# A change to a kernel

A Trainium2 kernel in Tile for eight cores. Each change is traced through the code before it is run; then its result is given, and at the end why.

## The reference

~~~python
import math
import jax, jax.numpy as jnp
from jax import lax
import numpy as np
D_MODEL = 1024
BATCH = 1
SEQ = 2048
DEPTH = 1
D_CONV = 512
CONV_K = 3
N_HEADS = 8
HEAD_DIM = 64
D_ATTN = N_HEADS * HEAD_DIM
N_IDX_HEADS = 8
IDX_DIM = 64
TOPK_MAX = 256
Q_BLOCK = 128
N_BUCKETS = 32
MAX_EXACT = 16
MAX_DISTANCE = 128
D_FF = -(-8 * D_MODEL // (3 * 256)) * 256
EPS = 1e-6
PROJ_SIZES = (
    D_CONV, D_CONV, D_CONV,
    D_ATTN, HEAD_DIM, HEAD_DIM,
    N_IDX_HEADS * IDX_DIM, IDX_DIM,
    N_IDX_HEADS,
    D_MODEL, D_MODEL,
)
N_PROJ = int(sum(PROJ_SIZES))
PROJ_SPLITS = [int(v) for v in np.cumsum(PROJ_SIZES)[:-1]]
kernel_name = "hybrid_shortconv_dsa_gated_block"
def rms_norm(x, g):
    xf = x.astype(jnp.float32)
    y = xf * lax.rsqrt(jnp.mean(xf * xf, axis=-1, keepdims=True) + EPS)
    return (y * g.astype(jnp.float32)).astype(x.dtype)
def rel_bucket(dist):
    n = jnp.maximum(dist, 0)
    large = MAX_EXACT + (jnp.log(jnp.maximum(n, 1).astype(jnp.float32) / MAX_EXACT)
                         / math.log(MAX_DISTANCE / MAX_EXACT)
                         * (N_BUCKETS - MAX_EXACT)).astype(jnp.int32)
    large = jnp.minimum(large, N_BUCKETS - 1)
    return jnp.where(n < MAX_EXACT, n, large)
def short_conv_mixer(gate_b, gate_c, x_a, conv_w):
    u = gate_c * x_a
    rhs = conv_w[:, None, :].astype(u.dtype)
    y = lax.conv_general_dilated(u, rhs, window_strides=(1,), padding=[(CONV_K - 1, 0)],
                                 dimension_numbers=("NWC", "WIO", "NWC"),
                                 feature_group_count=D_CONV)
    return gate_b * y
def dsa_attention(q, k, v, iq, ik, iw, rel_bias):
    bsz, seq_len = q.shape[0], q.shape[1]
    k_top = min(TOPK_MAX, seq_len // 4)
    n_blk = seq_len // Q_BLOCK
    iw = iw * (N_IDX_HEADS ** -0.5 * IDX_DIM ** -0.5)
    s_pos = jnp.arange(seq_len, dtype=jnp.int32)
    t_blocks = s_pos.reshape(n_blk, Q_BLOCK)
    def to_blocks(a):
        return jnp.moveaxis(a.reshape(bsz, n_blk, Q_BLOCK, *a.shape[2:]), 1, 0)
    gather = jax.vmap(lambda arr, ind: arr[ind])
    def block_fn(args):
        q_b, iq_b, iw_b, t_b = args
        dots = jnp.einsum("bthd,bsd->bths", iq_b, ik)
        score = jnp.einsum("bth,bths->bts", iw_b, jax.nn.relu(dots)).astype(jnp.float32)
        causal = s_pos[None, :] <= t_b[:, None]
        score = jnp.where(causal[None], score, -jnp.inf)
        _, idx = lax.top_k(score, k_top)
        valid = idx <= t_b[None, :, None]
        k_sel = gather(k, idx)
        v_sel = gather(v, idx)
        logits = jnp.einsum("bthd,btkd->bhtk", q_b, k_sel).astype(jnp.float32) * (HEAD_DIM ** -0.5)
        bias = rel_bias[rel_bucket(t_b[None, :, None] - idx)]
        logits = logits + jnp.moveaxis(bias, -1, 1).astype(jnp.float32)
        logits = jnp.where(valid[:, None], logits, -jnp.inf)
        p = jax.nn.softmax(logits, axis=-1).astype(v.dtype)
        o = jnp.einsum("bhtk,btkd->bthd", p, v_sel)
        return o.reshape(bsz, Q_BLOCK, D_ATTN)
    out = lax.map(block_fn, (to_blocks(q), to_blocks(iq), to_blocks(iw), t_blocks))
    return jnp.moveaxis(out, 0, 1).reshape(bsz, seq_len, D_ATTN)
def setup_float32(seed: int = 0) -> dict:
    key = jax.random.key(0)
    ks = jax.random.split(key, 16)
    f32 = jnp.float32
    nrm = lambda k, shape, scale: jax.random.normal(k, shape, f32) * scale
    return {
        "x": nrm(ks[0], (BATCH, SEQ, D_MODEL), 1.0),
        "g_mix": 1.0 + nrm(ks[1], (DEPTH, D_MODEL), 0.02),
        "w_in": nrm(ks[2], (DEPTH, D_MODEL, N_PROJ), D_MODEL ** -0.5),
        "b_gate": nrm(ks[3], (DEPTH, 2 * D_MODEL), 0.02),
        "conv_w": nrm(ks[4], (DEPTH, CONV_K, D_CONV), CONV_K ** -0.5),
        "w_branch_a": nrm(ks[5], (DEPTH, D_CONV, D_MODEL), D_CONV ** -0.5),
        "w_branch_b": nrm(ks[6], (DEPTH, D_ATTN, D_MODEL), D_ATTN ** -0.5),
        "w_out": nrm(ks[7], (DEPTH, D_MODEL, D_MODEL), D_MODEL ** -0.5),
        "rel_bias": nrm(ks[8], (N_BUCKETS, N_HEADS), 0.5),
        "g_ffn": 1.0 + nrm(ks[9], (DEPTH, D_MODEL), 0.02),
        "w_ffn_gate": nrm(ks[10], (DEPTH, D_MODEL, D_FF), D_MODEL ** -0.5),
        "w_ffn_up": nrm(ks[11], (DEPTH, D_MODEL, D_FF), D_MODEL ** -0.5),
        "w_ffn_down": nrm(ks[12], (DEPTH, D_FF, D_MODEL), D_FF ** -0.5),
        "g_final": 1.0 + nrm(ks[13], (D_MODEL,), 0.02),
    }
def reference_float32(x, g_mix, w_in, b_gate, conv_w, w_branch_a, w_branch_b, w_out, rel_bias,
              g_ffn, w_ffn_gate, w_ffn_up, w_ffn_down, g_final):
    bsz, seq_len, _ = x.shape
    for layer in range(DEPTH):
        h = rms_norm(x, g_mix[layer])
        proj = h @ w_in[layer]
        (c_b, c_c, c_x, q, k, v, iq, ik, iw, g_a, g_b) = jnp.split(proj, PROJ_SPLITS, axis=-1)
        y_a = short_conv_mixer(c_b, c_c, c_x, conv_w[layer]) @ w_branch_a[layer]
        attn = dsa_attention(q.reshape(bsz, seq_len, N_HEADS, HEAD_DIM), k, v,
                             iq.reshape(bsz, seq_len, N_IDX_HEADS, IDX_DIM), ik, iw, rel_bias)
        y_b = attn @ w_branch_b[layer]
        gates = jax.nn.sigmoid(jnp.concatenate([g_a, g_b], axis=-1) + b_gate[layer])
        merged = gates[..., :D_MODEL] * y_a + gates[..., D_MODEL:] * y_b
        x = x + merged @ w_out[layer]
        h2 = rms_norm(x, g_ffn[layer])
        x = x + (jax.nn.silu(h2 @ w_ffn_gate[layer]) * (h2 @ w_ffn_up[layer])) @ w_ffn_down[layer]
    return rms_norm(x, g_final)
_drawn_inputs = setup_float32
def setup_float32(seed=0):
    import zlib
    import numpy as np
    out = dict(_drawn_inputs(seed))
    spreads = {}
    factors = {'b_gate': 8.0, 'rel_bias': 3.096, 'g_ffn': 4.255, 'g_final': 2.743}
    for name, (base, spread) in spreads.items():
        noise = np.random.default_rng([zlib.crc32(name.encode()), seed]).standard_normal(out[name].shape)
        drawn = base * np.exp(spread * noise) if base else spread * noise
        out[name] = __import__('jax').numpy.asarray(drawn.astype(out[name].dtype))
    for name, factor in factors.items():
        out[name] = (out[name] * factor).astype(out[name].dtype)
    return out
def setup_inputs():
    return {k: jnp.asarray(v).astype(jnp.bfloat16) for k, v in setup_float32(0).items()}
def reference(**inputs):
    out = reference_float32(**{k: v.astype(jnp.float32) for k, v in inputs.items()})
    return jax.tree.map(lambda v: v.astype(jnp.bfloat16), out)
~~~

## The kernel

This version passes the check below. Parts that the changes do not touch are left out, as marked.

~~~python
import math
from contextlib import ExitStack
import numpy as np
import ml_dtypes
import concourse.bass as bass
from concourse import mybir
from concourse.libnrt import PhysicalAddress, get_dma_mask_from_physical, logical_to_physical_core_id
BF = mybir.dt.bfloat16
F32 = mybir.dt.float32
F16 = mybir.dt.float16
ALU = mybir.AluOpType
AF = mybir.ActivationFunctionType
AX = mybir.AxisListType
S, D, H, DFF, TOPK = 2048, 1024, 8, 2816, 256
NFB = DFF // 128
EPS = 1e-6
BIG = 1e30
N_ITER = (9, 10)
SAFE = 60.0
GROUPS = [list(range(8))]
def input_shard_spec():
    return {}
def _bucket(n):
    n = np.maximum(n, 0)
    with np.errstate(divide="ignore"):
        large = 16 + (
            np.log(np.maximum(n, 1).astype(np.float32) / np.float32(16))
            / np.float32(math.log(8.0))
            * np.float32(16)
        ).astype(np.int32)
    return np.where(n < 16, n, np.minimum(large, 31))
# ... lines 32 to 60 left out
    def phys(r):
        return logical_to_physical_core_id(arm.logical - arm.logical % 8 + r, arm.node_id_4 & 1, trn_type="TRN2")
# ... lines 63 to 74 left out
def kernel(tc, ins, outs):
    nc = tc.nc
    V, A, G, PE, SP = nc.vector, nc.scalar, nc.gpsimd, nc.tensor, nc.sync
# ... lines 78 to 91 left out
    ET = mybir.EngineType
    with ExitStack() as st:
# ... lines 94 to 101 left out
        def cst(shape, dt, name, **kw):
            return const.tile(shape, dt, name=name, **kw)
        def at(shape, dt, name, **kw):
            return att.tile(shape, dt, name=name, **kw)
        def small(name, n=1):
            return const.tile([128, n], F32, name=name)
        def pacc(shape=(128, 512), dt=F32):
            return acc.tile(list(shape), dt, name="acc", tag="acc")
        def pbig():
            return big.tile([128, 1024], F32, name="big", tag="big")
        def wload(src, c, n, after=None, late=False):
            if late:
                t = ffp.tile([128, c, n], BF, name="wf", tag="wf", bufs=4)
            else:
                t = wp.tile([128, c, n], BF, name="w", tag="w")
            d = SP.dma_start(out=t[:], in_=src)
            if after is not None:
                tc.add_manual_dep(d.ins, after.ins.name, mybir.DependencyInfo(mybir.DependencyClass.Sync, mybir.DependencyReason.DATA), reason="send first")
            return t
# ... lines 121 to 142 left out
        A.dma_start(out=grow[:], in_=ins["g_mix"][0:1, :])
        A.dma_start(out=ctab[:], in_=id_d[:, :])
        SP.dma_start(out=xh[0:2, :], in_=x[bass.ds((pid * 16 + 2046) % 2048, 2), :])
        A.dma_start(out=xh[2:32, :], in_=xb[bass.ds((pid * 16 + 126) // 128, 15), bass.ds((pid * 16 + 126) % 128, 2), :])
        for lo, hi in ((640, 712), (0, 128), (128, 640)):
            SP.dma_start(out=w_kvi[:, :, lo:hi], in_=w_in[:, :, 2048 + lo : 2048 + hi])
        w_q = wload(w_in[:, :, 1536:2048], 8, 512)
        SP.dma_start(out=tok[1][:], in_=tok_d[bass.ds(pid * 256 + 128, 128), :])
# ... lines 151 to 162 left out
        def warmup(n):
            for _ in range(n):
                ps = pacc()
                PE.matmul(ps[:], warm[:, 0:128], warm[:], start=True, stop=True)
        warmup(8)
        V.memset(mhalf[:], -0.5)
        V.memset(phalf[:], 0.5)
        V.memset(ones[:], 1.0)
        G.iota(iota8[:], pattern=[[1, 8]], base=0, channel_multiplier=0, allow_small_or_imprecise_dtypes=True)
        vw = at([128, 16, 65], BF, "vw")
        V.memset(vw[:, :, 64:65], 1.0)
        wsum = at([128, 2, 1152], BF, "wsum")
        G.memset(wsum[:], 0.0)
        iota = at([128, 1024], F16, "iota", tag="T5")
        G.iota(iota[:], pattern=[[1, 1024]], base=0, channel_multiplier=0, allow_small_or_imprecise_dtypes=True)
        past, tri = at([128, 1024], BF, "past"), at([128, 1024], BF, "tri")
        def rms(src, gb, dst, p, tag, sq="A", halves=1):
            ss, rs = small(f"ss{tag}"), small(f"rs{tag}")
            if sq == "A":
                A.activation(dst, src, AF.Square, accum_out=ss[:p, :])
            else:
                V.scalar_tensor_tensor(dst, src, 1.0, src, ALU.mult, ALU.mult, accum_out=ss[:p, :])
            V.tensor_scalar(ss[:p, :], ss[:p, :], 1.0 / D, EPS, ALU.mult, ALU.add)
            G.tensor_tensor(rs[:p, :], ss[:p, :], mhalf[:p, :], ALU.pow)
            def scale(k):
                n = D // halves
                sl = slice(n * k, n * k + n)
                V.scalar_tensor_tensor(dst[:, sl], src[:, sl], rs[:p, :], gb[:p, sl], ALU.mult, ALU.mult)
# ... lines 191 to 195 left out
        def transposed(src, dst, copies, idle=0):
            for k in range(2):
                tp = pacc([128, 4, 128], BF)
                for c in range(4):
                    PE.transpose(tp[:, c, :], src[:, 512 * k + 128 * c : 512 * k + 128 * c + 128], ident)
                warmup(idle)
                copies[k](dst[:, 4 * k : 4 * k + 4], tp[:].rearrange("p c (g t) -> p c g t", t=16) if len(dst.shape) == 4 else tp[:])
        every = at([64, 8, 3, 256], BF, "every", tag="T0")
        cc_cm = tc.collective(replica_groups=GROUPS, shared_outs=[every[:]], sems=1)
        cc = cc_cm.__enter__()
        gmix = pbig()
        for k in range(2):
            PE.matmul(gmix[:, 512 * k : 512 * k + 512], ones1, grow[:, 512 * k : 512 * k + 512], start=True, stop=True)
        warmup(6)
        pm0, pm0b, pm1, rm = small("pm0"), small("pm0b"), small("pm1"), small("rm", 2)
        sq = at([128, 512], BF, "sq", tag="on1")
        A.activation(hs[0][:, 0:512], xs[0][:, 0:512], AF.Square, scale=1 / 32, accum_out=pm0[:])
        V.scalar_tensor_tensor(sq[:], xs[0][:, 512:D], 1.0 / D, xs[0][:, 512:D], ALU.mult, ALU.mult, accum_out=pm0b[:])
        A.activation(hs[1][:], xs[1][:], AF.Square, scale=1 / 32, accum_out=pm1[:])
        V.tensor_scalar(pm0[:], pm0[:], pm0b[:], EPS, ALU.add, ALU.add)
        G.tensor_tensor(rm[:, 0:1], pm0[:], mhalf[:], ALU.pow)
        def scaled(s, k):
            sl = slice(512 * k, 512 * k + 512)
            V.scalar_tensor_tensor(hs[s][:, sl], xs[s][:, sl], rm[:, s : s + 1], gmix[:, sl], ALU.mult, ALU.mult)
        scaled(0, 0)
        V.tensor_scalar(pm1[:], pm1[:], EPS, None, ALU.add)
        G.tensor_tensor(rm[:, 1:2], pm1[:], mhalf[:], ALU.pow)
        scaled(0, 1), scaled(1, 0), scaled(1, 1)
        transposed(hs[0], hTg[:, :, 0:8, 2:18], (A.copy, A.copy), 2)
        transposed(hs[1], hTg[:, :, 8:16, 2:18], (A.copy, V.tensor_copy), 1)
        sch = rms(xh[:], gmix, hh[:], 32, "mh")
        def mm_cols(ps, wt, lo, n, halo=False):
            if not halo:
                ps = ps.rearrange("n (g t) -> n g t", t=16)
            for c in range(8):
                PE.matmul(ps, wt[:, c, lo : lo + n], hT[:, c, :] if halo else hTg[:, c, :, 2:18], start=c == 0, stop=c == 7)
        mine = at([64, 3, 256], BF, "mine")
        iwT = at([8, 256], BF, "iwT")
        ps = pacc([72, 256])
        mm_cols(ps[:], w_kvi, 640, 72)
        A.copy(mine[:, 1, :], ps[0:64, :])
        V.tensor_copy(iwT[:], ps[64:72, :])
        ps = pacc([128, 256])
        mm_cols(ps[:], w_kvi, 0, 128)
        A.copy(mine[:, 0, :], ps[0:64, :])
        last = V.tensor_copy(mine[:, 2, :], ps[64:128, :])
        sch(0)
        cc.remote_dma_broadcast_einops(
            every[:].rearrange("p r i t -> p r (i t)"), mine[:].rearrange("p i t -> p (i t)"),
            remote_sem=cc.sems[0], repeat="R p f -> S p R f")
        cc.wait_inc(cc.sems[0], 16, acquire=[every[:]])
        cc_cm.__exit__(None, None, None)
        w_g = [wload(w_in[:, :, 2760:3272], 8, 512, after=last)]
        w_cx = wload(w_in[:, :, 1024:1536], 8, 512)
        w_cc = wload(w_in[:, :, 512:1024], 8, 512)
        w_cb = wload(w_in[:, :, 0:512], 8, 512)
        w_g += [wload(w_in[:, :, 2760 + 512 * i : 3272 + 512 * i], 8, 512) for i in range(1, 4)]
        SP.dma_start(out=gffn[:], in_=ins["g_ffn"][0].partition_broadcast(128))
        w_a = wload(wa_d, 4, 1024)
        w_b = wload(wb_d, 4, 1024)
        w_o = [wload(wo_d[:, :, 512 * i : 512 * i + 512], 8, 512) for i in range(2)]
        iqG = at([64, 16, 8, 16], BF, "iqG")
        qT = at([128, 4, 256], BF, "qT")
        rdiff = cst([128, 8], F32, "rdiff")
        rhi = cst([128, 8], BF, "rhi")
        for b in range(4):
            ps = pacc([128, 256])
            mm_cols(ps[:], w_kvi, 128 + 128 * b, 128)
            for par in range(2):
                (V.tensor_copy if par else A.copy)(iqG[:, :, 2 * b + par, :], ps[64 * par : 64 * par + 64, :].rearrange("p (g t) -> p g t", t=16))
        tp = pacc([128, 8, 32], BF)
        for c in range(8):
            PE.transpose(tp[:, c, :], hh[:, 128 * c : 128 * c + 128], ctab[0:32, 0:32])
        V.tensor_copy(hTg[:, :, :, 0:2], tp[:].rearrange("p c (g t) -> p c g t", t=2))
        ps = pacc([128, 2, 8, 16])
        PE.matmul(ps[:].rearrange("p s g t -> p (s g t)"), headrow, iwT[:], start=True, stop=True)
        for s in range(2):
            V.tensor_tensor(wsum[:, s].rearrange("p (g x) -> p g x", x=144)[:, :, 0:16], ps[:, s], own16[:, None, :].broadcast_to([128, 8, 16]), ALU.mult)
        def q_unit(b):
            ps = pacc([128, 256])
            mm_cols(ps[:], w_q, 128 * b, 128)
            A.mul(qT[:, b, :], ps[:], 0.125)
        for b in range(3):
            q_unit(b)
        biasT = at([128, 2, 4, 32], BF, "biasT")
        def bias_unit():
            ps = pacc([128, 2, 4, 4, 8])
            for j in range(2):
                for g in range(4):
                    o = 128 * (1 - j) + 12 - 4 * g
                    PE.matmul(ps[:, j, g], oh[:, o : o + 128], bd[:].rearrange("p i h -> p (i h)"), start=j == 0 and g == 0, stop=True, skip_group_check=True)
            for par in range(2):
                for j in range(2):
                    V.tensor_copy(biasT[:, par, :, 16 * j : 16 * j + 16], ps[:, j].rearrange("p g i h -> p h (g i)")[:, par::2])
        pT = cst([128, 28], F32, "pT")
        pTh = cst([128, 16], F32, "pTh")
        yaT = cst([128, 4, 256], BF, "yaT")
        cv = {}
        def conv_part(b, k):
            halo = k < 2
            ps = pacc([128, 288 if halo else 256])
            mm_cols(ps[:], (w_cx, w_cc, w_cb)[k], 128 * b, 128, halo=halo)
            t = const.tile([128, 288], F32, name=f"cv{k}", tag=f"cv{k}", bufs=1 if k == 2 else 2)
            A.copy(t[:, : 288 if halo else 256], ps[:])
            cv[k] = t
            if k == 1:
                u = cv[0]
                uv = u[:].rearrange("p (g t) -> p g t", t=18)
                y = const.tile([128, 16, 16], F32, name="y", tag="y", bufs=1)
                cv["y"] = y
                G.tensor_tensor(u[:], u[:], t[:], ALU.mult)
                def tap(d):
                    return pT[:, 4 * d + b : 4 * d + b + 1, None].broadcast_to([128, 16, 16])
                G.tensor_tensor(y[:], uv[:, :, 0:16], tap(0), ALU.mult)
                tv = t[:, 0:256].rearrange("p (g t) -> p g t", t=16)
                for d in (1, 2):
                    G.tensor_tensor(tv, uv[:, :, d : 16 + d], tap(d), ALU.mult)
                    G.tensor_tensor(y[:], y[:], tv, ALU.add)
            if k == 2:
                G.tensor_tensor(yaT[:, b, :], t[:, 0:256], cv["y"][:].rearrange("p g t -> p (g t)"), ALU.mult)
        ev = every[:].rearrange("p r i (b t) -> p i b r t", t=16)
        wins = [at([128 - 64 * i, 2048], BF, f"win{i}") for i in range(2)]
        wv = at([64, 2048], BF, "wv", tag="T4")
        def spread(dst, lo, i, s, eng):
            o = dst[lo : lo + 64, 1024 * s : 1024 * s + 1024].rearrange("p (b r t) -> p b r t", r=8, t=16)
            eng(o, ev[:, i, 8 * s : 8 * s + 8])
        sqq = cst([128, 1024], BF, "sqq", tag="mt")
        sqk = cst([128, 2048], BF, "sqk", tag="xr0")
        bmax, nmax, lim, prod, flag = small("bmax"), small("nmax", 2), small("lim"), small("prod", 4), small("flag")
        nmb, okb = cst([128, 2], BF, "nmb"), cst([1, 1], BF, "okb")
        unsafe = cst([1, 1], mybir.dt.int32, "unsafe")
        def squares():
            G.tensor_tensor(sqq[:], qT[:].rearrange("p h t -> p (h t)"), qT[:].rearrange("p h t -> p (h t)"), ALU.mult)
            G.tensor_tensor(sqk[:], wins[0][:], wins[0][:], ALU.mult)
        def norms():
            ps = big.tile([128, 24], F32, name="big", tag="big")
            for c in range(24):
                src = sqq[:, 128 * c : 128 * c + 128] if c < 8 else sqk[:, 128 * c - 1024 : 128 * c - 896]
                PE.matmul(ps[:, c : c + 1], src, ones[:, 0:1], start=True, stop=True, skip_group_check=True)
            V.tensor_reduce(nmb[:, 0:1], ps[:, 0:8], AX.X, ALU.max)
            V.tensor_reduce(nmb[:, 1:2], ps[:, 8:24], AX.X, ALU.max)
        def bias_bound():
            bd2 = cst([128, 32, 8], F32, "bd2", tag="on")
            V.tensor_tensor(bd2[:], relb[:], r31[:, None, :].broadcast_to([128, 32, 8]), ALU.subtract)
            V.tensor_reduce(bmax[:], bd2[:].rearrange("p b h -> p (b h)"), AX.X, ALU.max, apply_absolute_value=True)
            V.tensor_scalar(lim[:], bmax[:], -1.0, SAFE, ALU.mult, ALU.add)
            V.tensor_scalar(lim[:], lim[:], 0.0, None, ALU.max)
            V.tensor_tensor(lim[:], lim[:], lim[:], ALU.mult)
        def safety():
            ps = big.tile([1, 2, 128], BF, name="big", tag="big")
            for k in range(2):
                PE.transpose(ps[:, k, :], nmb[:, k : k + 1], ident)
            yield
            V.tensor_reduce(prod[0:1, 0:2], ps[:], AX.X, ALU.max)
            V.scalar_tensor_tensor(prod[0:1, 2:3], prod[0:1, 0:1], 0.5, prod[0:1, 1:2], ALU.mult, ALU.mult)
            V.tensor_tensor(okb[:], prod[0:1, 2:3], lim[0:1, :], ALU.is_lt)
            yield
            pf = big.tile([128, 1], F32, name="big", tag="big")
            PE.matmul(pf[:], ones1, okb[:], start=True, stop=True)
            yield
            V.tensor_scalar(unsafe[:], okb[:], -1.0, 1.0, ALU.mult, ALU.add)
            V.tensor_copy(flag[:], pf[:])
            yield
        class Sl:
            pass
        sl = [Sl(), Sl()]
        for s in range(2):
            o = sl[s]
            o.W = 1024 * (s + 1)
            o.ng = o.W // 512
            o.raw = at([128, o.W], F32, f"raw{s}", tag=("T3", "T6")[s])
            o.st6 = at([128, o.ng, 6], F32, f"st6{s}")
            for n in ("mu", "e2", "sd", "nlo", "wd", "sa", "sb", "y", "ny", "nz", "dd", "hi", "chi", "thr"):
                setattr(o, n, small(f"{n}{s}"))
            o.mv, o.v8 = small(f"mv{s}", 2), small(f"v8{s}", 8)
            o.cn, o.c2 = small(f"cn{s}", N_ITER[s]), small(f"c2{s}", N_ITER[s])
        need = small("need")
        for o in sl:
            V.memset(o.y[:], 0.5)
            V.memset(o.ny[:], -0.5 + 2.0**-22)
        V.memset(need[:], sl[0].W - 2 * TOPK + 0.5)
        def scores(s, relu_dve, extra=None):
            o = sl[s]
            q = 2 * s
            items = [[(q, 7, 512, 0), (q, 6, 512, 512)], [(q, 5, 512, 0), (q, 4, 512, 512)],
                      [(q, 3, 512, 0), (q, 2, 384, 512), (q, 0, 128, 896)],
                      [(q, 1, 256, 0), (q + 1, 7, 512, 512), (q + 1, 5, 256, 256)],
                      [(q + 1, 6, 384, 0), (q + 1, 4, 128, 384)]]
            items += [[(q, g, 512, 0), (q, g - 1, 512, 512)] for q in range(2 * s) for g in (7, 5, 3, 1)]
            if s == 0:
                assert TOPK == 256
                items = items[:2] + [[(0, 3, 512, 0), (0, 2, 384, 512), (1, 4, 128, 896)], [(1, 7, 512, 0), (1, 5, 256, 512)], [(1, 6, 384, 0)]]
            n = len(items)
            lasts = {}
            for i, it in enumerate(items):
                for k, (q, g, w, at_) in enumerate(it):
                    lasts[q] = (i, k)
            rts, scs = {}, {}
            def dots(i):
                d = pbig()
                w_ = 0
                for q, g, w, a in items[i]:
                    PE.matmul(d[:, a : a + w], iqG[:, 8 * s + g].rearrange("p h t -> p (h t)"),
                              wins[1][0:64, 512 * q : 512 * q + w], start=True, stop=True, skip_group_check=True)
                    w_ = max(w_, a + w)
                r = att.tile([128, 1024], BF, name="r", tag="r", bufs=6)
                if relu_dve(i):
                    V.tensor_scalar(r[:, 0:w_], d[:, 0:w_], 0.0, None, ALU.max)
                else:
                    A.activation(r[:, 0:w_], d[:, 0:w_], AF.Relu)
                rts[i] = r
            def sums(i):
                r = rts.pop(i)
                done = []
                for k, (q, g, w, a) in enumerate(items[i]):
                    new = q not in scs
                    if new:
                        scs[q] = pacc()
                    last = lasts[q] == (i, k)
                    PE.matmul(scs[q][:, 0:w], wsum[:, s, 128 * g : 128 * g + 128], r[:, a : a + w], start=new, stop=last, skip_group_check=True)
                    if last:
                        done.append(q)
                if s:
                    for q in done:
                        stats(q)
                    ready.extend(done)
            def stats(q):
                z = 512 * (q - 2 * s)
                if z >= 0:
                    V.tensor_tensor(scs[q][:], scs[q][:], past[:, z : z + 512], ALU.mult)
                V.bn_stats(o.st6[:, q, :], scs[q][:])
            o.stats = stats
            def masked(g):
                sc = scs.pop(g)
                q = 512 * (g - o.ng + 2)
                r = o.raw[:, 512 * g : 512 * g + 512]
                A.copy(r, sc[:])
                if q >= 0:
                    G.tensor_tensor(r, r, tri[:, q : q + 512], ALU.add)
            ready, held = [], []
            for i in range(0, n, 2):
                dots(i)
                if i + 1 < n:
                    dots(i + 1)
                if i >= 2:
                    sums(i - 2), sums(i - 1)
                for g in held:
                    masked(g)
                held, ready[:] = list(ready), []
                if extra and i in extra:
                    extra[i]()
            for i in range((n - 1) // 2 * 2, n):
                sums(i)
            for g in held:
                masked(g)
            def fin():
                if s:
                    for g in list(scs):
                        masked(g)
                    return
                new_s16(0)
                for g in list(scs):
                    sc = scs.pop(g)
                    h = slice(512 * g, 512 * g + 512)
                    PE.matmul(sc[:], ident, tri[:, h], start=False, stop=True, skip_group_check=True)
                    A.activation(o.s16[:, h], sc[:], AF.Relu, bias=o.sb[:], scale=o.sa[:])
                    A.activation(o.raw[:, h], sc[:], AF.Identity, bias=o.nlo[:])
            return fin
        def bracket(s):
            o, tk = sl[s], tok[s]
            mv, mu, e2, sd = o.mv, o.mu, o.e2, o.sd
            V.bn_aggr(mv[:], o.st6[:].rearrange("p g s -> p (g s)"))
            V.tensor_scalar(mu[:], mv[:, 0:1], tk[:, 0:1], None, ALU.mult)
            V.scalar_tensor_tensor(e2[:], mv[:, 0:1], mv[:, 0:1], mv[:, 1:2], ALU.mult, ALU.add)
            V.tensor_tensor(sd[:], mu[:], mu[:], ALU.mult)
            V.scalar_tensor_tensor(e2[:], e2[:], tk[:, 0:1], sd[:], ALU.mult, ALU.subtract)
            V.tensor_scalar(e2[:], e2[:], 0.0, None, ALU.max)
# ... lines 473 to 475 left out
            def rest():
                V.scalar_tensor_tensor(o.nlo[:], sd[:], tk[:, 1:2], mu[:], ALU.mult, ALU.subtract)
                V.tensor_scalar(o.wd[:], o.wd[:], sd[:], tk[:, 4:5], ALU.mult, ALU.add)
                V.reciprocal(o.sa[:], o.wd[:])
                V.tensor_tensor(o.sb[:], o.nlo[:], o.sa[:], ALU.mult)
            return rest
        def new_s16(s):
            o = sl[s]
            o.s16 = at([128, o.W], F16, f"s16{s}", tag=("TL2", "TL1")[s])
            o.j = at([128, o.W], F16, f"j16{s}", tag=("T5", "T0")[s])
        def normalized():
            o, n = sl[1], 1024
            new_s16(1)
            A.activation(o.s16[:, 0:n], o.raw[:, 0:n], AF.Relu, bias=o.sb[:], scale=o.sa[:])
            V.tensor_scalar(o.raw[:, n:], o.raw[:, n:], o.nlo[:], 0.0, ALU.add, ALU.max)
            V.tensor_scalar(o.s16[:, n:], o.raw[:, n:], o.sa[:], None, ALU.mult)
        def clamped():
            o = sl[1]
            A.activation(o.raw[:, 0:1024], o.raw[:, 0:1024], AF.Relu, bias=o.nlo[:])
        def search(s, *its, mid=()):
            o = sl[s]
            mid = list(mid)
            for i in its:
                V.tensor_scalar(o.j[:], o.s16[:], o.y[:], 0.0, ALU.is_ge, ALU.add, accum_out=o.cn[:, i : i + 1])
                if mid and i == its[-1]:
                    mid.pop(0)()
                V.tensor_scalar(o.dd[:], o.cn[:, i : i + 1], float(TOPK), 0.5, ALU.is_ge, ALU.subtract)
                V.scalar_tensor_tensor(o.y[:], o.dd[:], 2.0 ** -(i + 1), o.y[:], ALU.mult, ALU.add)
        def search0(*its):
            o = sl[0]
            for i in its:
                y, z = ((o.ny, o.nz), (o.nz, o.ny))[i % 2]
                A.activation(o.j[:], o.s16[:], AF.Sign, bias=y[:], accum_out=o.cn[:, i : i + 1])
                A.activation(o.dd[:], o.cn[:, i : i + 1], AF.Sign, bias=need[:])
                A.activation(z[:], o.dd[:], AF.Identity, bias=y[:], scale=-(2.0 ** -(i + 2)))
        def to_dve(n):
            o = sl[0]
            V.tensor_scalar(o.y[:], (o.ny, o.nz)[n % 2][:], -1.0, None, ALU.mult)
            V.tensor_scalar(o.cn[:, 0:n], o.cn[:, 0:n], 0.5, float(o.W // 2), ALU.mult, ALU.add)
# ... lines 515 to 532 left out
        def flip_mask(s, q, eng):
            o = sl[s]
            if q == 0:
                o.mT = at([128, o.W // 128, 128], BF, f"mT{s}", tag=("T8", "T4")[s])
            ps = pacc([128, 8, 128], BF)
            for g in range(8):
                PE.transpose(ps[:, g, :], o.sel[:, 1024 * q + 128 * g : 1024 * q + 128 * g + 128], ident)
            eng(o.mT[:, 8 * q : 8 * q + 8, :], ps[:])
        gate = cst([128, 16, 256], BF, "gate")
        mg = cst([128, 8, 256], BF, "mg")
        def gate_unit(b):
            ps = pacc([128, 256])
            mm_cols(ps[:], w_g[b // 4], 128 * (b % 4), 128)
            A.activation(gate[:, b, :], ps[:], AF.Tanh, bias=pTh[:, b : b + 1], scale=0.5)
        def a_unit(b):
            ps = pacc([128, 2, 256])
            for e in range(2):
                for c in range(4):
                    PE.matmul(ps[:, e, :], w_a[:, c, 128 * (b + e) : 128 * (b + e) + 128], yaT[:, c, :], start=c == 0, stop=c == 3)
            V.scalar_tensor_tensor(gate[:, b : b + 2, :], gate[:, b : b + 2, :], 1.0, ps[:], ALU.add, ALU.mult)
# ... lines 553 to 558 left out
        def fill(n, keep=0):
            for _ in range(min(n, len(units) - keep)):
                units.pop(0)()
        attnT = cst([128, 4, 256], BF, "attnT")
        def exact(s, on):
            W, nch = 1024 * (s + 1), 8 * (s + 1)
            sel = sl[s].sel
            L = at([128, W], F32, "xl", tag="T0")
            P = at([128, W], BF, "xp", tag="T5")
            off = at([128, W], F32, "xo", tag="T6")
            PT = at([128, 16, 128], BF, "xt", tag="T3")
            qh = att.tile([128, 8, 128], BF, name="xq", tag="r", bufs=6)
            q1 = att.tile([128, 128], BF, name="xq1", tag="r", bufs=6)
            bh = att.tile([128, 8, 32], BF, name="xbh", tag="r", bufs=6)
            zb = att.tile([128, 288], BF, name="xz", tag="r", bufs=6)
            m, den = small(f"xm{s}"), small(f"xd{s}")
            V.tensor_scalar(off[:], sel[:], 1.0, BIG, ALU.subtract, ALU.mult)
            V.memset(zb[:], 0.0)
            for par in range(2):
                V.tensor_copy(qh[0:64, par::2, :], qT[64 * par : 64 * par + 64, :, 128 * s : 128 * s + 128])
                V.tensor_copy(bh[:, par::2, :], biasT[:, par])
            onv = on[:].rearrange("p h a d -> p (h a) d")
            with tc.For_i(0, 8) as h:
                V.tensor_copy(zb[:, None, 128:160], bh[:, bass.ds(h, 1), :])
                V.tensor_copy(q1[0:64, None, :], qh[0:64, bass.ds(h, 1), :])
                for g in range(W // 512):
                    ps = pacc()
                    near = [c for c in range(4 * g, 4 * g + 4) if c - 8 * s >= -1]
                    PE.matmul(ps[:], q1[0:64, :], wins[0][0:64, 512 * g : 512 * g + 512], start=True, stop=not near, skip_group_check=True)
                    for c in near:
                        o, z = 128 * (c - 4 * g), 128 - 16 * (c - 8 * s)
                        PE.matmul(ps[:, o : o + 128], zb[:, z : z + 128], ident, start=False, stop=True, skip_group_check=True)
                    V.tensor_tensor(L[:, 512 * g : 512 * g + 512], ps[:], sel[:, 512 * g : 512 * g + 512], ALU.mult)
                V.tensor_tensor(L[:], L[:], off[:], ALU.add)
# ... lines 593 to 605 left out
        def attend(s, extra=None, pool=(), before=None, steps=None):
# ... lines 607 to 609 left out
            def qk(c):
                j = c - 8 * s
                lo = 16 * max(j, 0)
                n = 128 - lo
                b0, b1 = (16 if j < 0 else 0), (16 if j == 7 else 32)
                L = pbig()
                Lv = L[:].rearrange("p (a x) -> p a x", a=2)[:, :, 0 : 4 * n].rearrange("p a (h t) -> p a h t", h=4)
                for par in range(2):
                    PE.matmul(Lv[:, par], wins[0][64 * par : 64 * par + 64, 128 * c : 128 * c + 128],
                              qT[64 * par : 64 * par + 64, :, 128 * s + lo : 128 * s + 128], start=True, stop=j < -1, skip_group_check=True)
                if j >= -1:
                    for par in range(2):
                        PE.matmul(Lv[:, par, :, 0 : b1 - b0], ident, biasT[:, par, :, b0:b1], start=False, stop=True, skip_group_check=True)
                p = att.tile([128, 8, 128], BF, name="p", tag="r", bufs=6)
                if lo:
                    G.memset(p[:, :, 0:lo], 0.0)
                A.activation(p[:, :, lo:].rearrange("p (a h) t -> p a h t", a=2), Lv, AF.Exp, scale=flag[:])
                pms[c] = p
            def mul(c):
                lo = 16 * max(c - 8 * s, 0)
                p = pms[c]
                (G if c in pool else V).tensor_tensor(p[:, :, lo:], p[:, :, lo:], ob.mT[:, c, None, lo:].broadcast_to([128, 8, 128 - lo]), ALU.mult)
            def pv(c):
                pm = pms.pop(c)
                for par in range(2):
                    for hp in range(4):
                        PE.matmul(o[par][:, hp, :], pm[:, 4 * par + hp, :], vw[:, c, :], start=c == 0 and hp == 0, stop=c == nch - 1, skip_group_check=True)
            qk(0), qk(1)
            yield
# ... lines 639 to 643 left out
            for c in range(0, nch, 2):
                if c == 0:
                    o += [pacc([128, 4, 65]) for _ in range(2)]
                if c + 4 < nch:
                    for d in range(2):
                        qk(c + 4 + d)
                        if extra and d - 2 + c in extra and c == 0:
                            extra[d - 2]()
                pv(c), pv(c + 1)
                if c + 2 < nch:
                    mul(c + 2)
                if steps and c in steps:
                    search(0, *steps[c], mid=[lambda: mul(c + 3)])
                elif c + 2 < nch:
                    mul(c + 3)
                if extra and c in extra:
                    extra[c]()
            yield
            rec = small(f"rec{s}", 8)
            on = att.tile([128, 4, 2, 64], BF, name=f"on{s}", tag=f"on{s}")
            for par in range(2):
                V.reciprocal(rec[:, 4 * par : 4 * par + 4], o[par][:, :, 64])
                V.scalar_tensor_tensor(on[:, :, par, :], o[par][:, :, 0:64], 0.5, rec[:, 4 * par : 4 * par + 4, None].broadcast_to([128, 4, 64]), ALU.mult, ALU.mult)
            def flip():
                ps = pacc([128, 4, 128], BF)
                for hp in range(4):
                    PE.transpose(ps[:, hp, :], on[:, hp].rearrange("p a d -> p (a d)"), ident)
                V.tensor_copy(attnT[:, :, 128 * s : 128 * s + 128], ps[:])
            yield flip, on
        x1 = [cst([128, D], F32, f"x1{s}", tag=f"xr{s}") for s in range(2)]
        h2T = cst([128, 8, 2, 128], BF, "h2T")
        sf, x1g = [small(f"sf{s}", 2) for s in range(2)], {}
        def post_b(s, b):
            cs = slice(128 * s, 128 * s + 128)
            ps = pacc([128, 4, 128])
            for e in range(4):
                for c in range(4):
                    PE.matmul(ps[:, e, :], w_b[:, c, 128 * (b + e) : 128 * (b + e) + 128], attnT[:, c, cs], start=c == 0, stop=c == 3)
            t = at([128, 4, 128], F32, "mt", tag=("T3", "T5", "T8", "T4")[2 * s + b // 4])
            V.scalar_tensor_tensor(t[:], gate[:, 8 + b : 12 + b, cs], 1.0, ps[:], ALU.add, ALU.mult)
            (V if b else G).tensor_tensor(mg[:, b : b + 4, cs], t[:], gate[:, b : b + 4, cs], ALU.add)
        def post_o(s, n, between=None):
            cs = slice(128 * s, 128 * s + 128)
            ps = pacc()
            for c in range(8):
                if c == 5 and between:
                    between()
                PE.matmul(ps[:], mg[:, c, cs], w_o[n][:, c, :], start=c == 0, stop=c == 7)
            h = slice(512 * n, 512 * n + 512)
            V.tensor_tensor(x1[s][:, h], ps[:], xs[s][:, h], ALU.add)
            if n == 0:
                x1g[s] = at([128, D], F32, f"x1g{s}", tag=("T0", "T6")[s])
            A.activation(hs[s][:, h], x1[s][:, h], AF.Square, scale=1 / 32, accum_out=sf[s][:, n : n + 1])
            (V if n else G).tensor_tensor(x1g[s][:, h], x1[s][:, h], gffn[:, h], ALU.mult)
        def post_n(s):
            V.tensor_scalar(sf[s][:, 0:1], sf[s][:, 0:1], sf[s][:, 1:2], EPS, ALU.add, ALU.add)
            G.tensor_tensor(sf[s][:, 1:2], sf[s][:, 0:1], mhalf[:], ALU.pow)
            V.tensor_scalar(hs[s][:, 0:512], x1g[s][:, 0:512], sf[s][:, 1:2], None, ALU.mult)
            A.activation(hs[s][:, 512:D], x1g[s][:, 512:D], AF.Copy, scale=sf[s][:, 1:2])
        def post_t(s):
            transposed(hs[s], h2T[:, :, s, :], (A.copy, V.tensor_copy))
        def ffw(q):
            n = min(512, DFF - 512 * q)
            return [wload(d[:, :, 512 * q : 512 * q + n], 8, n, late=q > 1) for d in (wg_d, wu_d)]
        def ffn_slot(q, ws, b, s):
            pg, pu = pacc([128, 4, 128]), pacc([128, 4, 128])
            for w, p in zip(ws, (pg, pu)):
                for e in range(4):
                    for c in range(8):
                        PE.matmul(p[:, e, :], w[:, c, 128 * (b + e) : 128 * (b + e) + 128], h2T[:, c, s, :], start=c == 0, stop=c == 7)
            f = 4 * q + b
            sg = ffp.tile([128, 4, 128], F32, name="sg", tag="sg", bufs=3)
            A.activation(sg[:], pg[:], AF.Silu)
            V.tensor_tensor(ff[:, f : f + 4, s, :], sg[:], pu[:], ALU.mult)
        def ffn_both(q, ws, b):
            pg, pu = pacc([128, 2, 256]), pacc([128, 2, 256])
            for w, p in zip(ws, (pg, pu)):
                for e in range(2):
                    for c in range(8):
                        PE.matmul(p[:, e, :], w[:, c, 128 * (b + e) : 128 * (b + e) + 128], h2T[:, c].rearrange("p s t -> p (s t)"), start=c == 0, stop=c == 7)
            f = 4 * q + b
            sg = ffp.tile([128, 2, 256], F32, name="sg", tag="sg", bufs=3)
            A.activation(sg[:], pg[:], AF.Silu)
            V.tensor_tensor(ff[:, f : f + 2].rearrange("p f s t -> p f (s t)"), sg[:], pu[:], ALU.mult)
        for s in range(2):
            spread(wins[1], 0, 1, s, V.tensor_copy)
        V.tensor_scalar(past[:], iota[:], tok[1][:, 6:7], None, ALU.is_le)
        V.tensor_scalar(tri[:], iota[:], tok[1][:, 6:7], -BIG, ALU.is_gt, ALU.mult)
        for lo in (0, 64):
            for s in range(2):
                spread(wins[0], lo, 0, s, G.tensor_copy)
        for s in range(2):
            spread(wv, 0, 2, s, G.tensor_copy)
        def values():
            for q in range(2):
                ps = pacc([128, 8, 64], BF)
                for g in range(8):
                    c = 8 * q + g
                    PE.transpose(ps[:, g, :], wv[:, 128 * c : 128 * c + 128], ctab[0:64, 0:64])
                A.copy(vw[:, 8 * q : 8 * q + 8, 0:64], ps[:])
        bd = cst([128, 4, 8], BF, "bd")
        def small_inputs():
            ps = pacc([128, 28], BF)
            PE.transpose(ps[:], prow[:], ctab[0:28, 0:28])
            V.tensor_copy(pT[:], ps[:])
            V.tensor_scalar(pTh[:], pT[:, 12:28], 0.5, None, ALU.mult)
            V.tensor_scalar(pT[:, 0:12], pT[:, 0:12], 0.5, None, ALU.mult)
            V.tensor_scalar(hTg[:, :, 0, 0:2], hTg[:, :, 0, 0:2], hflag[:], None, ALU.mult)
            V.tensor_tensor(rdiff[:], rel4[:], r31[:], ALU.subtract)
            V.tensor_copy(rhi[:], rdiff[:])
            V.memset(bd[:], 0.0)
            for i in range(4):
                V.tensor_copy(bd[32 * i : 32 * i + 32, i, :], rhi[32 * i : 32 * i + 32, :])
        units.insert(5, bias_unit)
        units.insert(7, values)
        fin1 = scores(1, lambda i: i % 2 == 1, {0: lambda: q_unit(3), 2: small_inputs, 6: squares, 10: bias_bound})
        r1 = bracket(1)
        def begin(s, fin, rest):
            fin()
            rest()
            normalized()
        safe = safety()
        fin0 = scores(0, lambda i: False, {
            0: lambda: (fill(1), begin(1, fin1, r1), norms(), search(1, 0), fill(1)),
            2: lambda: (next(safe), search(1, 1), next(safe), fill(1)),
            4: lambda: (next(safe), search(1, 2), next(safe), clamped(), fill(1)),
        })
        f0, res = [], []
        a0 = attend(0, {0: lambda: fill(1), 4: lambda: fill(1)}, before=lambda: res.append(next(a1)))
        extra1 = {
            -2: lambda: fill(1), -1: lambda: fill(1),
            4: lambda: fill(1), 6: lambda: next(f0[0]),
            8: lambda: (next(f0[0]), fill(1)), 10: lambda: next(f0[0]), 12: lambda: next(a0),
            14: lambda: (flip_mask(0, 0, V.tensor_copy), next(a0))}
        a1 = attend(1, extra1, pool=(9, 11, 13), steps={0: (5,), 2: (6, 7), 4: (8,)})
        sl[0].stats(0)
        fill(2)
        next(a1)
        search(1, 3)
        sl[0].stats(1)
        r0 = bracket(0)
        fill(2)
        next(a1)
# ... lines 787 to 796 left out
        for k, _ in enumerate(finish_top(1)):
# ... lines 798 to 801 left out
            if k > 0:
                fill(1)
        flip_mask(1, 0, V.tensor_copy), flip_mask(1, 1, A.copy)
        to_dve(5)
        danger = nc.values_load(unsafe[0:1, 0:1], min_val=0, max_val=1)
# ... lines 807 to 828 left out
        ff = ffp.tile([128, NFB, 2, 128], BF, name="ff")
# ... lines 830 to 843 left out
        fin = [ffp.tile([128, 8, D], BF, name=f"fin{s}") for s in range(2)]
        with tc.collective(replica_groups=GROUPS, shared_outs=[f[:] for f in fin], sems=14) as c2:
            for s in range(2):
                x2 = ffp.tile([128, D], F32, name="x2", tag="x2")
                xg = ffp.tile([128, D], F32, name="xg", tag="xg")
                o = ffp.tile([128, D], BF, name=f"o{s}")
                sp = small(f"sp{s}", 3)
                rs = small(f"rs{s}")
                for i, (lo, n) in enumerate(((0, 512), (512, 384), (896, 128))):
                    sl = slice(lo, lo + n)
                    ps = pacc()
                    for f in range(NFB):
# ... lines 856 to 868 left out
                def store(r, src):
                    SP.dma_start(out=rows[:, r], in_=src)
# ... lines 871 to 874 left out
~~~

## The check

Each version is built for the chip and then run in the instruction-level simulator with its race detector on. The run must end, and the outputs must be finite and agree with the reference within bounds. A version can fail by a data race, a semaphore race, a deadlock, NaN or inf, wrong values, a read of memory that it has not written, or a refusal by the build. The simulator fills memory that was never written with NaN and refuses most reads of bytes that still belong to an earlier tile. Tile gives a tile its slot at its first write; tiles of one tag take their slots in the order in which the code first writes them, while other ready work may be reordered; a deadlock over slots is found when the kernel is built.

## Change 1, to the kernel above

~~~diff
--- before.py
+++ after.py
@@ -254,7 +254,7 @@
         w_a = wload(wa_d, 4, 1024)
         w_b = wload(wb_d, 4, 1024)
         w_o = [wload(wo_d[:, :, 512 * i : 512 * i + 512], 8, 512) for i in range(2)]
-        iqG = at([64, 16, 8, 16], BF, "iqG")
+        iqG = at([128, 8, 8, 16], BF, "iqG")
         qT = at([128, 4, 256], BF, "qT")
         rdiff = cst([128, 8], F32, "rdiff")
         rhi = cst([128, 8], BF, "rhi")
@@ -262,7 +262,9 @@
             ps = pacc([128, 256])
             mm_cols(ps[:], w_kvi, 128 + 128 * b, 128)
             for par in range(2):
-                (V.tensor_copy if par else A.copy)(iqG[:, :, 2 * b + par, :], ps[64 * par : 64 * par + 64, :].rearrange("p (g t) -> p g t", t=16))
+                pr = ps[64 * par : 64 * par + 64, :].rearrange("p (g e t) -> p g e t", e=2, t=16)
+                for e in range(2):
+                    (V.tensor_copy if par else A.copy)(iqG[64 - 64 * e : 128 - 64 * e, :, 2 * b + par, :], pr[:, :, e])
         tp = pacc([128, 8, 32], BF)
         for c in range(8):
             PE.transpose(tp[:, c, :], hh[:, 128 * c : 128 * c + 128], ctab[0:32, 0:32])
@@ -314,7 +316,7 @@
             if k == 2:
                 G.tensor_tensor(yaT[:, b, :], t[:, 0:256], cv["y"][:].rearrange("p g t -> p (g t)"), ALU.mult)
         ev = every[:].rearrange("p r i (b t) -> p i b r t", t=16)
-        wins = [at([128 - 64 * i, 2048], BF, f"win{i}") for i in range(2)]
+        wins = [at([128, 2048], BF, f"win{i}") for i in range(2)]
         wv = at([64, 2048], BF, "wv", tag="T4")
         def spread(dst, lo, i, s, eng):
             o = dst[lo : lo + 64, 1024 * s : 1024 * s + 1024].rearrange("p (b r t) -> p b r t", r=8, t=16)
@@ -377,26 +379,28 @@
         def scores(s, relu_dve, extra=None):
             o = sl[s]
             q = 2 * s
-            items = [[(q, 7, 512, 0), (q, 6, 512, 512)], [(q, 5, 512, 0), (q, 4, 512, 512)],
-                      [(q, 3, 512, 0), (q, 2, 384, 512), (q, 0, 128, 896)],
-                      [(q, 1, 256, 0), (q + 1, 7, 512, 512), (q + 1, 5, 256, 256)],
-                      [(q + 1, 6, 384, 0), (q + 1, 4, 128, 384)]]
-            items += [[(q, g, 512, 0), (q, g - 1, 512, 512)] for q in range(2 * s) for g in (7, 5, 3, 1)]
+            items = [[(q, 3, 512, 0), (q, 6, 512, 512)], [(q, 7, 512, 0), (q, 2, 384, 512)],
+                     [(q + 1, 7, 512, 0), (q + 1, 4, 128, 512)],
+                     [(q, 5, 512, 0), (q, 0, 128, 512), (q + 1, 6, 384, 640)],
+                     [(q, 1, 256, 0), (q, 4, 512, 512), (q + 1, 5, 256, 256)]]
+            items += [[(q, g, 512, 0), (q, h, 512, 512)] for q in range(2 * s) for g, h in ((3, 6), (7, 2), (5, 0), (1, 4))]
             if s == 0:
                 assert TOPK == 256
-                items = items[:2] + [[(0, 3, 512, 0), (0, 2, 384, 512), (1, 4, 128, 896)], [(1, 7, 512, 0), (1, 5, 256, 512)], [(1, 6, 384, 0)]]
+                items = [[(0, 3, 512, 0), (0, 6, 512, 512)], [(0, 7, 512, 0), (0, 2, 384, 512)],
+                         [(1, 7, 512, 0), (0, 4, 512, 512)], [(0, 5, 512, 0), (1, 6, 384, 512), (1, 4, 128, 896)], [(1, 5, 256, 0)]]
             n = len(items)
             lasts = {}
             for i, it in enumerate(items):
                 for k, (q, g, w, at_) in enumerate(it):
                     lasts[q] = (i, k)
-            rts, scs = {}, {}
+            rts, scs, begun = {}, {}, set()
             def dots(i):
                 d = pbig()
                 w_ = 0
                 for q, g, w, a in items[i]:
-                    PE.matmul(d[:, a : a + w], iqG[:, 8 * s + g].rearrange("p h t -> p (h t)"),
-                              wins[1][0:64, 512 * q : 512 * q + w], start=True, stop=True, skip_group_check=True)
+                    lo = 64 - 64 * (g % 2)
+                    PE.matmul(d[:, a : a + w], iqG[lo : lo + 64, (8 * s + g) // 2].rearrange("p h t -> p (h t)"),
+                              wins[1][lo : lo + 64, 512 * q : 512 * q + w], start=True, stop=True, skip_group_check=True)
                     w_ = max(w_, a + w)
                 r = att.tile([128, 1024], BF, name="r", tag="r", bufs=6)
                 if relu_dve(i):
@@ -412,7 +416,10 @@
                     if new:
                         scs[q] = pacc()
                     last = lasts[q] == (i, k)
-                    PE.matmul(scs[q][:, 0:w], wsum[:, s, 128 * g : 128 * g + 128], r[:, a : a + w], start=new, stop=last, skip_group_check=True)
+                    lo, n_ = (0, 128) if q == 2 * s + 1 and g == 7 else (64 * (g // 4), 64)
+                    first = (q, lo) not in begun and (q, 0, 128) not in begun
+                    begun.update(((q, lo), (q, lo, n_)))
+                    PE.matmul(scs[q][lo : lo + n_, 0:w], wsum[:, s, 128 * g + lo : 128 * g + lo + n_], r[:, a : a + w], start=first, stop=last, skip_group_check=True)
                     if last:
                         done.append(q)
                 if s:
@@ -726,7 +733,8 @@
             A.activation(sg[:], pg[:], AF.Silu)
             V.tensor_tensor(ff[:, f : f + 2].rearrange("p f s t -> p f (s t)"), sg[:], pu[:], ALU.mult)
         for s in range(2):
-            spread(wins[1], 0, 1, s, V.tensor_copy)
+            for lo in (0, 64):
+                spread(wins[1], lo, 1, 1 - s, A.copy if lo and not s else V.tensor_copy)
         V.tensor_scalar(past[:], iota[:], tok[1][:, 6:7], None, ALU.is_le)
         V.tensor_scalar(tri[:], iota[:], tok[1][:, 6:7], -BIG, ALU.is_gt, ALU.mult)
         for lo in (0, 64):
~~~

### Trace

1. Hunks in order.
   - `iqG` goes from `[64, 16, 8, 16]` to `[128, 8, 8, 16]`.
   - Its copies are split by `e`, the parity of the group, into two partition halves.
   - `wins[1]` grows from 64 to 128 partitions.
   - The `items` lists for s=1 and s=0 are reordered.
   - `dots` takes stationary and moving operands at partition `lo`, 0 or 64.
   - `sums` writes 64 rows of an `acc` bank per matmul, or all 128 for group 7 of q=2s+1, with a new start flag held in `begun`.
   - `spread` fills both halves of `wins[1]`, one of the four calls on ScalarE.

2. Space. `iqG` drops from 16·8·16·2 = 4096 to 2048 bytes per partition. `wins[1]` stays at 2048·2 = 4096 bytes, since fewer partitions reserved the same bytes on all 128. There is no growth.

3. `iqG` layout, writer against reader. The source is `ps[64 * par : 64 * par + 64, :].rearrange("p (g e t) -> p g e t", e=2, t=16)`, and 256 = 8·2·16, so source group 2g+e lies at `[g, e]`. With e=0 (even groups) the target is partitions 64..127; with e=1 it is 0..63. Both sides are `[64, 8, 16]`. The reader uses `lo = 64 - 64 * (g % 2)`: even g gives 64, odd gives 0. Its index is `(8 * s + g) // 2`; s=1, g=7 gives 7, the last index. As 8s is even, parity of g is parity of the group. Over b=0..3 and par=0,1 the head index 2b+par covers 0..7, so every byte has a writer.

4. `wins[1]`. For s=0 the calls fill half 1 (columns 1024..2047): lo=0 on VectorE and lo=64 on ScalarE. For s=1 both fill half 0 on VectorE. All four quarters are written before the first `dots` in code order. The source is `ev`, 64 partitions of `every`, acquired by `cc.wait_inc(cc.sems[0], 16, acquire=[every[:]])`. The ScalarE read is an ordinary tracked tile read of SBUF. Its four-dimensional shape `[64, 8, 8, 16]` is partitions plus three free dims, the shape VectorE already copies here. Readers slice `wins[1][lo : lo + 64, 512 * q : 512 * q + w]`, so both matmul operands start on the same partition.

5. Do the new item lists keep all the work?
   - s=1, q=2: groups 3, 6, 7, 5, 4 at 512, 2 at 384, 0 at 128, 1 at 256; q+1: 7 at 512, 4 at 128, 6 at 384, 5 at 256. This is the old set.
   - The full blocks pair (3,6), (7,2), (5,0), (1,4): eight groups each.
   - s=0: q=0 has 3, 6, 7, 2, 4, 5 and q=1 has 7, 6, 4, 5. Groups 0 and 1 were also absent before, under `assert TOPK == 256`.

   Offsets leave no gap below `w_`: for s=1, 1024, 896, 640, 512+128+384 = 1024, and 256+256+512 = 1024; for s=0, 1024, 896, 1024, 1024, 256. The Relu therefore reads only written PSUM.

6. Row tiles sharing a bank. `dots` now uses K=64 at rows 0 and rows 64, and the Trainium skill's PSUM page warns that matmuls from different row tiles must not write one bank at the same time, with software responsible. Does any item mix parities in a bank? Bank 0 of `big` holds offsets 0..511.
   - s=1 item 0: 3 in bank 0, 6 in bank 1.
   - Item 1: 7 and 2. Item 2: 7 and 4.
   - Item 3: 5 in bank 0; 0 at 512 and 6 at 640, both even, in bank 1.
   - Item 4: 1 at 0 and 5 at 256, both odd, in bank 0; 4 in bank 1.
   - Later pairs are odd then even. s=0 item 3: 5 in bank 0, 6 and 4 in bank 1; item 4 is 5 alone.

   Odd is always bank 0 and even always bank 1, and the slot's next user waits for the Relu. No matmul crosses a bank: 640+384 = 1024 and 256+256 = 512. The parity arrangement closes the collision question.

7. Is the half written by `sums` the right one? `wsum` holds group g's 16 columns at 144g, which is column 16g inside the slice from 128g. Groups 0..3 fall in rows 0..63 and 4..7 in 64..127, matching `64 * (g // 4)`. For g=7 the slice is 960..1023 and the data is at 1008..1023, inside it. Contraction remains all 128 partitions, so these are column tiles at 0 and 64 with matching output partitions.

8. Start flags. For q=2s the first matmul with lo=0 is group 3, 512 wide; with lo=64 it is group 6, 512 wide. Each gets `first` true, as neither `(q, 0)` nor `(q, 64)` is in `begun` and no `(q, 0, 128)` was added. The second start touches quadrants 2 and 3 only; on trn2 a start clears the bank over the written quadrants, so group 3's bits survive. For q=2s+1 group 7 comes first with `(0, 128)`, 512 wide, writing zeros to the other rows; `(q, 0, 128)` then makes `first` false for 4, 6, 5. Full blocks begin with (3,6) likewise. A row outside a narrow group's width was zeroed by its half's opener, so no cell is unwritten.

9. The `stop` flag lands on one half only. The PSUM page gives `last_mm` no effect on hardware, and `skip_group_check=True` remains. In `fin` for s=0, `PE.matmul(sc[:], ident, tri[:, h], start=False, ...)` adds over all 128 rows; both halves have all 512 bits set, so it accumulates.

10. Slots of `acc` for s=1, 13 items. At i=2 `scs[2]` opens; at i=4 `scs[3]` opens. At i=6 item 4 finishes both 2 and 3, and item 5 opens `scs[0]`: three live. At i=8 `masked` frees 2 and 3. At i=10 q=0 finishes and `scs[1]` opens; at i=12 `masked(0)` runs. The last trip finishes q=1, left to `fin1`. The old order also peaked at three: 2 and 3 still held when item 5 opened 0. No extra at i=6 takes an `acc` slot, since `squares` uses GpSimd. For s=0, `scs[0]` opens at i=2 and `scs[1]` at i=4, as before. `r` tiles remain one per item.

11. `stats` for q=2 and q=3 now both run after item 4. Each follows its own last matmul: `(q, 4, 512, 512)` is last for q and `(q + 1, 5, 256, 256)` last for q+1. The in-place `past` product therefore is not followed by another accumulation from `sums`.

12. Weighing. Nothing found stands. The riskiest new access is the pair of row tiles writing one `big` tile in `dots`; it is closed by the item lists, which keep odd groups in bank 0 and even ones in bank 1. Next is the split start, closed by 512-wide openers per half and quadrant-wise clearing. Each score row still has the same single nonzero contribution, so values should not move. The forecast is a pass.

Verdict before the run: it passes the check (chance of passing: 91 in 100).

### Result

The version passed the check.

## Why change 1 passed

A near version gave wrong values:

~~~text
AssertionError: relative error 3.665566e-02 > 2e-2
assert 0.03665566151682517 < 0.02
~~~

From that version to this one:

~~~diff
--- before.py
+++ after.py
@@ -381,6 +381,6 @@
             q = 2 * s
             items = [[(q, 3, 512, 0), (q, 6, 512, 512)], [(q, 7, 512, 0), (q, 2, 384, 512)],
+                     [(q + 1, 7, 512, 0), (q + 1, 4, 128, 512)],
                      [(q, 5, 512, 0), (q, 0, 128, 512), (q + 1, 6, 384, 640)],
-                     [(q + 1, 7, 512, 0), (q + 1, 4, 128, 512)],
                      [(q, 1, 256, 0), (q, 4, 512, 512), (q + 1, 5, 256, 256)]]
             items += [[(q, g, 512, 0), (q, h, 512, 512)] for q in range(2 * s) for g, h in ((3, 6), (7, 2), (5, 0), (1, 4))]
~~~

The easiest place to break is the opener of each score bank. `first` is true when neither `(q, lo)` nor `(q, 0, 128)` is in `begun`. For block `q + 1` only group 7 writes 128 rows, so it must precede every other group of that block. The item `[(q + 1, 7, 512, 0), (q + 1, 4, 128, 512)]` placed third ensures that: group 7 starts all 512 columns and 128 rows, and groups 4, 6 and 5 then add.

The near version puts `(q + 1, 6, 384, 640)` before it. For s=1, group 6 opens rows 64..127 of `scs[3]` and records `(3, 64)`. Group 7 then looks up `(3, 0)` and `(3, 0, 128)`, finds neither, and starts again over 128 rows. Its `wsum` slice is zero outside columns 112..127, so rows 96..111, holding group 6's scores over 384 keys, become zero. The selection changes for those sixteen queries while values stay finite, which fits `relative error 3.665566e-02 > 2e-2`. For s=0 the list is replaced, so only s=1 suffers.

The deciding rule is the PSUM page's: a start clears the bits over the written quadrants, then overwrites. The `begun` test is in the code.

On a chip. No chip run of this version is shown, and a pass in the simulator leaves that open.

The trace in hindsight. The forecast was right. Step 8 decided it: "For q=2s+1 group 7 comes first with `(0, 128)`, 512 wide", and the near run shows what happens when it does not. Recounted, 13 items for s=1, three live `acc` slots at i=6, and the bank split of each item all agree with the code. The pass settles, for the simulator, the paired row tiles of step 6 and the half-height starts of step 8. Step 12 ranks the row tiles above the opener, yet the opener is the part that the near run broke. No step rested on left-out lines.

To carry over. When matmuls of different heights build one PSUM bank, run the start flag over the item list in order and check that no later start covers rows an earlier matmul has already filled.
